# A change to a kernel

A Trainium2 kernel in raw Bass. Each change is traced through the code before it is run; then its result is given, and at the end why.

## The inputs

From the reference program:

~~~python
D_MODEL = 1024
BATCH = 1
SEQ = 512
DEPTH = 2
CHUNK = 64
N_MIXERS = 2
EPS = 1e-6
A_HEADS = 16
A_HEAD_DIM = 64
A_KV_HEADS = 2
A_GROUP = A_HEADS // A_KV_HEADS
A_WINDOW = 128
A_WINDOW_CHUNKS = A_WINDOW // CHUNK
ROPE_THETA = 500000.0
ROPE_DIM = A_HEAD_DIM // 4
A_Q_COLS = A_HEADS * A_HEAD_DIM
A_KV_COLS = A_KV_HEADS * A_HEAD_DIM
A_IN_COLS = A_Q_COLS + 2 * A_KV_COLS
R_HEADS = 4
R_QK_DIM = D_MODEL // R_HEADS
R_V_DIM = 2 * D_MODEL // R_HEADS
R_ROT_BASE = 10000.0
R_QK_COLS = R_HEADS * R_QK_DIM
R_V_COLS = R_HEADS * R_V_DIM
R_IN_COLS = 2 * R_QK_COLS + 2 * R_V_COLS
D_FF = 2816
CONV_WIDTH = 3
N_A_LAYERS = (DEPTH + 1) // 2
N_B_LAYERS = DEPTH // 2
kernel_name = "hybrid_swa_sink_retention_convffn"
_drawn_inputs = setup_inputs
def setup_inputs(seed: int = 0) -> dict:
    key = jax.random.key(seed)
    ks = jax.random.split(key, 14)
    f32 = jnp.float32
    def w(k, shape, fan_in):
        return jax.random.normal(k, shape, f32) * (fan_in ** -0.5)
    return {
        "x": jax.random.normal(ks[0], (BATCH, SEQ, D_MODEL), f32),
        "norm1_g": 1.0 + 0.02 * jax.random.normal(ks[1], (DEPTH, D_MODEL), f32),
        "norm2_g": 1.0 + 0.02 * jax.random.normal(ks[2], (DEPTH, D_MODEL), f32),
        "attn_w_qkv": w(ks[3], (N_A_LAYERS, D_MODEL, A_IN_COLS), D_MODEL),
        "attn_w_o": w(ks[4], (N_A_LAYERS, A_Q_COLS, D_MODEL), A_Q_COLS),
        "attn_q_gain": 1.0 + 0.02 * jax.random.normal(ks[5], (N_A_LAYERS, A_HEAD_DIM), f32),
        "attn_k_gain": 1.0 + 0.02 * jax.random.normal(ks[6], (N_A_LAYERS, A_HEAD_DIM), f32),
        "attn_sinks": 0.5 * jax.random.normal(ks[7], (N_A_LAYERS, A_HEADS), f32),
        "ret_w_in": w(ks[8], (N_B_LAYERS, D_MODEL, R_IN_COLS), D_MODEL),
        "ret_w_o": w(ks[9], (N_B_LAYERS, R_V_COLS, D_MODEL), R_V_COLS),
        "ffn_w_up": w(ks[10], (DEPTH, D_MODEL, 2 * D_FF), D_MODEL),
        "ffn_conv_w": w(ks[11], (DEPTH, CONV_WIDTH, 1, 2 * D_FF), CONV_WIDTH),
        "ffn_conv_b": 0.01 * jax.random.normal(ks[12], (DEPTH, 2 * D_FF), f32),
        "ffn_w_down": w(ks[13], (DEPTH, D_FF, D_MODEL), D_FF),
    }
def setup_inputs(seed=0):
    import zlib
    import numpy as np
    out = dict(_drawn_inputs(seed))
    spreads = {}
    factors = {'attn_q_gain': 8.0,
     'attn_k_gain': 8.0,
     'attn_sinks': 8.0,
     'ffn_conv_b': 4.667,
     'norm2_g': 2.923}
    for name, (base, spread) in spreads.items():
        noise = np.random.default_rng([zlib.crc32(name.encode()), seed]).standard_normal(out[name].shape)
        drawn = base * np.exp(spread * noise) if base else spread * noise
        out[name] = __import__('jax').numpy.asarray(drawn.astype(out[name].dtype))
    for name, factor in factors.items():
        out[name] = (out[name] * factor).astype(out[name].dtype)
    return out
~~~

## The kernel

This version passes the check below. Parts that the changes do not touch are left out, as marked.

~~~python
from contextlib import ExitStack
import numpy as np
import concourse.bass as bass
from concourse import mybir
F32 = mybir.dt.float32
F32R = mybir.dt.float32r
ALU = mybir.AluOpType
ACT = mybir.ActivationFunctionType
AX = mybir.AxisListType
P = 128
D = 1024
S = 512
KT = D // P
PT = S // P
EPS = 1e-6
CHUNK = 64
# ... lines 17 to 19 left out
A_SCALE = A_DH ** -0.5
# ... lines 21 to 26 left out
D_FF = 2816
FT = D_FF // P
UW = 2048
KVC = 256
KV_ACT = 2
WARM_COLS = 256
WARM_MMS = 4
HALF = S // 2
QUAD = UW // 4
T1, T4, T2, T3 = range(4)
# ... lines 37 to 44 stand in the diff
PAIR_Q = 1
PAIR_WO = 3
PAIR_UP = (5, 38)
PAIR_DN = (5 + FT // 2, 38 + FT // 2)
PAIR_RET = PAIR_DN[0] + DN_PAIRS
assert PAIR_RET == 22 and PAIR_RET + 4 * R_HEADS == PAIR_UP[1]
C_DMAS = 6
NORM_A, NORM_F0, NORM_R, NORM_F1 = range(4)
SQ_BASE = (0, KT, 2 * KT, 3 * KT + R_HEADS * RV_T)
SQ_HEAD = 3 * KT
XE_WH, XE_WO, XE_DN0 = 0, KT, 2 * KT
# ... lines 56 to 64 left out
XB = S // XT
CROSS_F0, CROSS_HEAD, CROSS_F1 = 0, 1, R_HEADS
ROW_F0, ROW_R, ROW_HEAD, ROW_F1 = 0, 1, 2, 1 + R_HEADS
def trunk(nc, x_first, xT, w_kv, w_q, w_ao, w_up0, w_dn0, w_ret, w_up1, w_dn1, conv, gain_col, gain_rot, sinks,
          ident_d, rot_a, rot_r, decay, root_mem, out):
    ctx = ExitStack()
    with ctx:
        def sb(name, shape, dt=F32, scope=ctx):
            return scope.enter_context(nc.sbuf_tensor(name, shape, dt))
        def sem(name):
            return ctx.enter_context(nc.semaphore(name))
# ... lines 76 to 81 stand in the diff
        w_hi = sb("w_hi", [P, 2, UW], F32R)
        w_lo = sb("w_lo", [P, 2, UW], F32R)
        ngain = sb("ngain", [P, GAINS])
        cvec = sb("cvec", [P, 2, FT, 8])
        ident = sb("ident", [P, P])
# ... lines 87 to 96 left out
        part = sb("part", [P, 4, XB])
        sel_r = sb("sel_r", [P, XT], F32R)
        part_r = sb("part_r", [P, 4, XB], F32R)
        ps = ctx.enter_context(nc.psum_tensor("ps", [P, 8, S], F32))
# ... lines 101 to 139 left out
        g_hi = sb("g_hi", [P, FT, S], F32R, scope=ffn)
        g_lo = sb("g_lo", [P, FT, S], F32R, scope=ffn)
# ... lines 142 to 177 left out
        tail_ok = sem("tail_ok")
# ... lines 179 to 184 left out
        w_loaded = [sem("w_loaded0"), sem("w_loaded1")]
        w_hi_ok, w_lo_ok, w_used = sem("w_hi_ok"), sem("w_lo_ok"), sem("w_used")
# ... lines 187 to 193 left out
        xe_ok = sem("xe_ok")
# ... lines 195 to 200 left out
        pool_step = sem("pool_step")
        kt_done, kt_ok, qt_done, qt_ok = (sem(n) for n in ("kt_done", "kt_ok", "qt_done", "qt_ok"))
        s_done, mx_ok, nm_ok, dm_ok, ex_ok, den_ok, rd_ok, pn_ok = (sem(n) for n in (
            "s_done", "mx_ok", "nm_ok", "dm_ok", "ex_ok", "den_ok", "rd_ok", "pn_ok"))
        nsink_ok = sem("nsink_ok")
        pz_ok = sem("pz_ok")
        pt_done, pt_ok, pv_done, ahi_ok, alo_ok = (sem(n) for n in (
            "pt_done", "pt_ok", "pv_done", "ahi_ok", "alo_ok"))
        u_ok, yb_ok, y1_ok, y_ok, ge_ok, gp_ok, ghi_ok, glo_ok = (sem(n) for n in (
            "u_ok", "yb_ok", "y1_ok", "y_ok", "ge_ok", "gp_ok", "ghi_ok", "glo_ok"))
        csr_ok, rt_ok, rot_ok, qhi_ok, qlo_ok, vhi_ok, vlo_ok = (sem(n) for n in (
            "csr_ok", "rt_ok", "rot_ok", "qhi_ok", "qlo_ok", "vhi_ok", "vlo_ok"))
        rs_done, pf_ok, phi_ok, plo_ok, gx_ok, sg_ok = (sem(n) for n in (
            "rs_done", "pf_ok", "phi_ok", "plo_ok", "gx_ok", "sg_ok"))
        o_done, on_ok, ot_ok, ohi_ok, olo_ok = (sem(n) for n in (
            "o_done", "on_ok", "ot_ok", "ohi_ok", "olo_ok"))
        ngain_ok, tf_ok, thi_ok, tlo_ok = (sem(n) for n in ("ngain_ok", "tf_ok", "thi_ok", "tlo_ok"))
        sum_ok, prod_done, mhi_ok, mlo_ok, ac_ok, cd_ok = (sem(n) for n in (
            "sum_ok", "prod_done", "mhi_ok", "mlo_ok", "ac_ok", "cd_ok"))
# ... lines 220 to 225 stand in the diff
            return PAIR_DN[layer] + n // 2, n % 2
        def down_group(layer, j):
            return DN_GROUPS * layer + j
        def down_form(f):
            if f == T2:
# ... lines 231 to 236 stand in the diff
            return td_sum[:, {T1: 0, T3: 1, T4: 2}[f], :, :]
        def value_forms(i):
            return ((0, wide(0)), (0, wide(1)), (1, wide(0)))[i]
        block = ctx.enter_context(nc.Block())
        def t_f32(f):
            return (sg[:, 0:2, :], sg[:, 2:4, :], sg[:, 0:2, :], pf[:, :, :])[f].rearrange("p a s -> p (a s)")
        def quad(q, q1=None):
            return slice(q * QUAD, (q + 1 if q1 is None else q1) * QUAD)
# ... lines 245 to 250 left out
        def q_sums(eng, n):
            if n % PT < PT - 1:
                eng.wait_ge(tile_done, TD_QKV + 3 * (n // PT + 1) + n % PT + 1)
            else:
                eng.wait_ge(w_used, 2 * (n // PT + 2))
# ... lines 256 to 264 left out
        KT_BANK, TT_BANK, PV_BANK = 2, 4, 5
# ... lines 266 to 268 left out
        def kv_load(eng, k):
            if k < KT:
                s, cols = kv_cols(k)
# ... lines 272 to 279 left out
        def _(sp):
            def load(src, pair, s, cols):
                sp.wait_ge(w_lo_ok, 2 * pair + s - 1)
                sp.dma_start(raw[:, s, 0:cols], src).then_inc(w_loaded[s], 16)
# ... lines 284 to 306 left out
            def spread(row, which, crossed=True):
                sp.wait_ge(row_ok, row + 1)
                if crossed:
                    sp.dma_start(root_mem.rearrange("t (c j) -> (t c) j", j=XT), root[:, 0:XT]).then_inc(row_out, 16)
                else:
                    sp.dma_start(root_mem, root[0:PT, :]).then_inc(row_out, 16)
                sp.wait_ge(row_out, 16 * row + 16)
                sp.dma_start(rbc[:, which, :],
                             root_mem.rearrange("t p -> (t p)").unsqueeze(0).to_broadcast([P, S])).then_inc(row_in, 16)
            def mlp(layer, w_up, w_dn):
                for j in range(2):
                    for s in range(2):
                        load(w_up[2 * j + s], PAIR_UP[layer] + j, s, UW)
                spread(ROW_F1 if layer else ROW_F0, 0)
                with sp.Fori(2, FT // 2) as j:
# ... lines 322 to 338 stand in the diff
            for s in range(2):
                load(w_ret[4 + s], PAIR_RET + 2, s, UW)
            for s in range(2):
                load_after_gates(w_ret[6 + s], PAIR_RET + 3, s, 0)
            with sp.Fori(0, R_HEADS - 1) as h:
                for i in range(4):
                    for s in range(2):
                        w_unit = rows(w_ret, 8 * h + 2 * (4 + i) + s)
# ... lines 347 to 355 left out
            for m in range(KT - 1):
                sp.wait_ge(xe_ok, XE_DN1 + m + 1)
                sp.dma_start(out[m], x[:, m, :]).then_inc(o_out, 16)
# ... lines 359 to 362 left out
        def _(act):
            for k in range(KV_ACT):
                kv_load(act, k)
            def split(pair, s, cols):
                act.wait_ge(w_loaded[s], 16 * (pair + 1))
                act.wait_ge(w_used, 2 * pair + s - 1)
                nc.scalar.activation(w_hi[:, s, 0:cols], raw[:, s, 0:cols], ACT.Copy).then_inc(w_hi_ok, 1)
            def hi_part(norm, m):
                nc.scalar.activation(h_hi[:, m, :], x[:, m, :], ACT.Copy,
                                     scale=gain[:, norm, m:m + 1]).then_inc(h_hi_ok, 1)
# ... lines 373 to 391 left out
            for k in range(KT):
                s, cols = kv_cols(k)
# ... lines 394 to 525 left out
            def mlp(layer, last_layer):
                up, dn = PAIR_UP[layer], PAIR_DN[layer]
                def up_pair(j, s, cols, first=False):
# ... lines 529 to 533 left out
                    for ab in range(2):
                        act.wait_ge(u_ok, 2 * f + ab + 1)
                        c = cvec[:, layer, bass.ds(i, 1), 4 * ab + 2:4 * ab + 4].rearrange("p o f -> p (o f)")
                        nc.scalar.activation(y[:, ab, :], u[:, ab, 2:S + 2], ACT.Identity,
                                             scale=c[:, 0:1], bias=c[:, 1:2]).then_inc(yb_ok, 1)
# ... lines 539 to 543 left out
                    nc.scalar.activation(g_hi[:, bass.ds(i, 1), :].rearrange("p o f -> p (o f)"), gp[:, :],
                                         ACT.Copy).then_inc(ghi_ok, 1)
                for s in range(2):
                    up_pair(0, s, UW, first=True)
                with act.Fori(1, FT // 2 - 1) as j:
                    for s in range(2):
                        up_pair(j, s, UW)
                for s in range(2):
                    up_pair(FT // 2 - 1, s, AW)
                def form_hi(f):
                    hi = down_form(f)[0]
# ... lines 555 to 590 stand in the diff
                    split(PAIR_RET, 1, UW)
            mlp(0, False)
            def split_summed(n, pair, s):
                act.wait_ge(sum_ok, 4 * n + 1)
                split(pair, s, UW)
            def mid_hi(n, s, i):
                act.wait_ge(prod_done, 6 * n + i + 1)
                act.wait_ge(sum_ok, 4 * n + i + 2)
                nc.scalar.activation(w_hi[:, s, quad(i)], raw[:, s, quad(i)], ACT.Copy).then_inc(mhi_ok, 1)
            def copy_c11(n, c, bank):
                act.wait_ge(prod_done, 6 * n + 2)
                nc.scalar.activation(c[:, 0, 0:HALF], ps[:, bank, HALF:S], ACT.Copy).then_inc(ac_ok, 1)
            def copy_lower(n, c, bank):
                act.wait_ge(prod_done, 6 * n + 4)
                nc.scalar.activation(c[:, 1, :], ps[:, bank + 1, :], ACT.Copy).then_inc(ac_ok, 1)
            def copy_c12(n, c, bank):
                act.wait_ge(prod_done, 6 * n + 5)
                nc.scalar.activation(c[:, 0, HALF:S], ps[:, bank, 0:HALF], ACT.Copy).then_inc(ac_ok, 1)
            def value_mid_hi(h, i):
                s, cols = value_forms(i)
# ... lines 611 to 617 left out
            def qkvg(h, first, final=False):
# ... lines 619 to 633 left out
                if first:
# ... lines 635 to 638 left out
                    for t in range(PT):
                        nc.scalar.activation(v_hi[:, t, :], ps[:, 4 + t, :], ACT.Copy,
                                             scale=rcol[:, 0, t:t + 1]).then_inc(vhi_ok, 1)
# ... lines 642 to 650 left out
                else:
# ... lines 652 to 661 left out
                    for a in range(2):
                        done = nc.scalar.activation(rt[:, 2 * a:2 * a + 2, HALF:S],
# ... lines 664 to 744 left out
        def _(dve):
            def split(pair, s, cols):
                dve.wait_ge(w_hi_ok, 2 * pair + s + 1)
                nc.vector.tensor_tensor(w_lo[:, s, 0:cols], raw[:, s, 0:cols], w_hi[:, s, 0:cols].bitcast(F32),
                                        ALU.subtract).then_inc(w_lo_ok, 1)
# ... lines 750 to 753 left out
            def lo_static(norm, m):
                lo_tile(norm, m, x[:, m, :], h_hi[:, m, :], h_lo[:, m, :], gain[:, norm, m:m + 1])
# ... lines 756 to 983 left out
            def mlp(layer, last_layer):
                up, dn = PAIR_UP[layer], PAIR_DN[layer]
                td = (TD_UP0, TD_UP1)[layer]
                def up_pair(j, s, cols, first=False):
# ... lines 988 to 1016 left out
                    nc.vector.tensor_tensor(g_lo[gi].rearrange("p o f -> p (o f)"), gp[:, :],
                                            g_hi[gi].rearrange("p o f -> p (o f)").bitcast(F32),
                                            ALU.subtract).then_inc(glo_ok, 1)
# ... lines 1020 to 1024 left out
                for s in range(2):
                    up_pair(FT // 2 - 1, s, AW)
                xe = (XE_DN0, XE_DN1)[layer]
                def form_lo(i, f):
                    hi, lo = down_form(f)
                    dve.wait_ge(fhi_ok, 4 * layer + i + 1)
                    if f == T2:
                        nc.vector.scalar_tensor_tensor(lo, down_sum(f), -1.0, hi.bitcast(F32), ALU.mult,
# ... lines 1033 to 1038 stand in the diff
                                            ALU.subtract).then_inc(dml_ok, 1)
                def add_part(dst, bank, cols, done):
                    nc.vector.tensor_tensor(dst, ps[:, bank, cols], dst, ALU.add).then_inc(done, 1)
# ... lines 1042 to 1048 stand in the diff
                    if j == 0:
                        for i, f in enumerate((T1, T4, T2, T3)):
                            form_lo(i, f)
# ... lines 1052 to 1102 stand in the diff
            def rotary(p, s, h, first=False):
                dve.wait_ge(w_used, 2 * p + s + 1)
                if first:
                    dve.wait_ge(csr_ok, 2)
                if s == 1:
# ... lines 1108 to 1113 left out
            def rotated_lo(h, s):
                for i in range(2):
                    n = 2 * s + i
                    dve.wait_ge(qhi_ok, 4 * h + n + 1)
                    nc.vector.tensor_tensor(qk_lo[:, n, :], rt[:, 2 * i, :], qk_hi[:, n, :].bitcast(F32),
                                            ALU.subtract).then_inc(qlo_ok, 1)
            def sum_first(n, pair, s):
                dve.wait_ge(w_loaded[s], 16 * (pair + 1))
# ... lines 1122 to 1136 left out
            def value_mid_lo(h, i):
                s, cols = value_forms(i)
# ... lines 1139 to 1166 left out
            def sub_lower(n, pair, s, c, bank):
                dve.wait_ge(w_used, 2 * pair + s + 1)
                low = c[:, 1, :].rearrange("p (a s) -> p a s", s=HALF)
                nc.vector.scalar_tensor_tensor(low, ps[:, bank, 0:HALF].unsqueeze(1).to_broadcast([P, 2, HALF]), -1.0,
                                               low, ALU.mult, ALU.subtract).then_inc(cd_ok, 1)
            def turned(f):
# ... lines 1173 to 1185 left out
                for k in range(KT // 2):
                    k1 = k + KT // 2
                    if f == 0:
                        last = nc.vector.scalar_tensor_tensor(dst[:, k, :], x[:, k, 0:HALF], gain[:, NORM_R, k:k + 1],
                                                              pf_half(k), ALU.mult, ALU.subtract)
                    elif f == 1:
                        last = nc.vector.scalar_tensor_tensor(dst[:, k, :], x[:, k1, HALF:S],
                                                              gain[:, NORM_R, k1:k1 + 1], pf_half(k), ALU.mult,
                                                              ALU.subtract)
                    elif f == 2:
                        last = nc.vector.scalar_tensor_tensor(dst[:, k, :], x[:, k, 0:HALF],
# ... lines 1197 to 1199 left out
                    else:
                        last = nc.vector.scalar_tensor_tensor(dst[:, k, :], x[:, k1, 0:HALF],
# ... lines 1202 to 1318 left out
                def gated(m):
                    dve.wait_ge(sq_ok, SQ_HEAD + 4 * h + m + 1)
                    dve.wait_ge(sg_ok, 4 * h + m + 1)
                    nc.vector.tensor_tensor(rt[:, m, :], ps[:, m, :], sg[:, m, :], ALU.mult).then_inc(on_ok, 1)
# ... lines 1323 to 1409 left out
        def _(pool):
            steps = [0]
            def step(ins):
                steps[0] += 1
                ins.then_inc(pool_step, 1)
                pool.wait_ge(pool_step, steps[0])
# ... lines 1416 to 1445 left out
            def token_sums(layer):
                def part(src, half, base):
                    return src[:, base:base + KB, half * HALF:(half + 1) * HALF].bitcast(F32)
                def ready(tiles):
                    pool.wait_ge(glo_ok, FT * layer + tiles)
                b11 = sq.rearrange("p a (b s) -> p (a b) s", s=HALF)
                b12 = down_sum(T2)
                t1, t3, t4 = (down_sum(f) for f in (T1, T3, T4))
                tt = nc.gpsimd.tensor_tensor
# ... lines 1455 to 1459 left out
                tt(t1, b11, b12, ALU.subtract).then_inc(fs_ok, 1)
                ready(2 * KB + 3)
                step(tt(t3, part(g_hi, 1, KB), b12, ALU.subtract))
                ready(2 * KB + 4)
                tt(t3, t3, part(g_lo, 1, KB), ALU.add).then_inc(fs_ok, 1)
                ready(2 * KB + 5)
                pool.wait_ge(fs_ok, 4 * layer + 2)
                tt(b12, b11, t3, ALU.add).then_inc(fs_ok, 1)
                ready(2 * KB + 6)
                pool.wait_ge(fs_ok, 4 * layer + 3)
# ... lines 1470 to 1475 stand in the diff
                    last = nc.gpsimd.tensor_tensor(rotg[:, i, cs, :, :], rota[:, cs, :, :],
                                                   grot[:, i, cs, :].unsqueeze(1).to_broadcast([P, PT, A_ROT]),
                                                   ALU.mult)
            step(last)
            pool.wait_ge(kvar_ok, 1)
# ... lines 1481 to 1595 left out
        def _(pe):
# ... lines 1597 to 1600 left out
            def weights(s, c0, c1):
                return w_hi[:, s, c0:c1], w_lo[:, s, c0:c1]
            def hidden(k, c0=0, c1=S):
                return h_hi[:, k, c0:c1], h_lo[:, k, c0:c1]
            def unit(pair, s):
                pe.wait_ge(w_lo_ok, 2 * pair + s + 1)
# ... lines 1607 to 1859 left out
            def product(dst, s, q, moving, start, first_k=0, last_k=KT // 2):
                for k in range(first_k, last_k):
                    c = q * QUAD + k * P
                    st, mv = weights(s, c, c + P), moving(k)
                    last = k == KT // 2 - 1
                    nc.tensor.matmul(dst, st[0], mv[0], start=start and k == 0, stop=False, skip_group_check=True)
                    nc.tensor.matmul(dst, st[0], mv[1], start=False, stop=False, skip_group_check=True)
                    done = nc.tensor.matmul(dst, st[1], mv[0], start=False, stop=last, skip_group_check=True)
                return done
            def mlp(layer):
                up, dn = PAIR_UP[layer], PAIR_DN[layer]
                norm = (NORM_F0, NORM_F1)[layer]
                def up_pair(j, s, first=False):
                    f = FT * layer + 2 * j + s
                    unit(up + j, s)
                    for ab in range(2):
# ... lines 1876 to 1892 left out
                        last.then_inc(w_used if ab else tile_done, 1)
                for s in range(2):
                    up_pair(0, s, first=True)
                with pe.Fori(1, FT // 2) as j:
                    for s in range(2):
                        up_pair(j, s)
                xe = (XE_DN0, XE_DN1)[layer]
                def formed(f):
                    hi, lo = down_form(f)
                    return lambda k: (hi[:, k, :], lo[:, k, :])
# ... lines 1903 to 1910 stand in the diff
                    for e in range(2):
                        pair, s = down_unit(layer, j, e)
                        unit(pair, s)
                        for k in range(KD):
                            t = 2 * KB + k
                            if j == 0 and e == 0 and (k == 0 or t >= FT - 4):
                                pe.wait_ge(glo_ok, FT * layer + (FT - 4 if k == 0 else t + 1))
                            st = weights(s, k * P, (k + 1) * P)
                            nc.tensor.matmul(ps[:, bank + e, :], st[0], g_hi[:, t, :], start=k == 0, stop=False,
                                             skip_group_check=True)
                            nc.tensor.matmul(ps[:, bank + e, :], st[0], g_lo[:, t, :], start=False, stop=False,
                                             skip_group_check=True)
                            last = nc.tensor.matmul(ps[:, bank + e, :], st[1], g_hi[:, t, :], start=False,
                                                    stop=k == KD - 1, skip_group_check=True)
                        last.then_inc(w_used, 1)
                    pair, s = down_unit(layer, j, 2)
                    unit(pair, s)
                    both = ps[:, bank + 2, 0:HALF]
                    product(both, s, 0, gated(0, 0), True).then_inc(dp_done, 1)
                    product(ps[:, bank, 0:HALF], s, 1, gated(0, KB), False).then_inc(dp_done, 1)
                    if j == 0:
                        pe.wait_ge(flo_ok, 4 * (layer + 1))
# ... lines 1933 to 1947 stand in the diff
            def turned(i):
                return lambda k: (tT_hi[:, i, k, :], tT_lo[:, i, k, :])
            def value_product(bank, c0, s, q, tokens, start):
                for j in range(2):
                    for k in range(KT // 2):
                        c = (q * KT // 2 + k) * HALF
                        st, mv = tokens(k), weights(s, c, c + HALF)
                        st = [part[:, j * P:(j + 1) * P] for part in st]
# ... lines 1956 to 1959 left out
                        done = nc.tensor.matmul(dst, st[1], mv[0], start=False, stop=last, skip_group_check=True)
                return done
            def left(bank):
                return ps[:, bank, 0:HALF]
            def right(bank):
                return ps[:, bank, HALF:S]
            def first_three(n, s, bank):
                product(left(bank), s, 0, pure(0, 0), True).then_inc(prod_done, 1)
# ... lines 1968 to 2100 left out
            def project(h, p):
                def part(s, e, first_k, last_k):
                    for k in range(first_k, last_k):
                        if s == 0 and e == 0:
                            pe.wait_ge(olo_ok, 4 * h + k + 1)
                        c = (e * RV_T + k) * P
                        done = mm3(ps[:, e, :], weights(s, c, c + P), (o_hi[:, k, :], o_lo[:, k, :]),
                                   k == 0, k == RV_T - 1)
                    return done
# ... lines 2110 to 2128 left out
        return (np.arange(S, dtype=np.float32)[:, None] * inv[None, :]).astype(np.float64)
# ... lines 2130 to 2139 left out
    return np.eye(P, dtype=np.float32), rot_a, rot_r, decay.astype(np.float32)
def kernel(x, norm1_g, norm2_g, attn_w_qkv, attn_w_o, attn_q_gain, attn_k_gain, attn_sinks,
# ... lines 2142 to 2156 left out
    def stationary(w, kt, per):
        n = w.shape[1] // P
        return w.reshape(kt, P, n // per, per, P).transpose(2, 1, 3, 0, 4).reshape(n // per, P, per * kt * P)
    wqkv = A(attn_w_qkv)[0]
    arrays["w_kv"] = c(moving(wqkv[:, D:], KVC).transpose(1, 0, 2).reshape(P, KT * KVC))
    arrays["w_q"] = c(np.concatenate([moving(wqkv[:, 0:S], S), moving(wqkv[:, S:D], S)]))
    wao = A(attn_w_o)[0].reshape(2, 4, P, 2, 4, P)
    arrays["w_ao"] = c(wao.transpose(0, 3, 2, 4, 1, 5).reshape(4, P, UW))
    for layer in range(2):
        wu = A(ffn_w_up)[layer].reshape(KT, P, 2, FT, P)
# ... lines 2167 to 2174 stand in the diff
    units = []
    for h in range(R_HEADS + 1):
        if h < R_HEADS:
            units += [stationary(wr[:, i * D + h * R_QK:i * D + (h + 1) * R_QK], KT, 2) for i in range(2)]
        if h > 0:
            units.append(stationary(wo[(h - 1) * R_V:h * R_V], RV_T, 4))
# ... lines 2181 to 2209 left out
~~~

## The check

Each version is built for the chip and then run in the instruction-level simulator with its race detector on. The run must end, and the outputs must be finite and agree with the reference within bounds. A version can fail by a data race, a semaphore race, a deadlock, NaN or inf, wrong values, a read of memory that it has not written, or a refusal by the build. The simulator fills memory that was never written with NaN and refuses most reads of bytes that still belong to an earlier tile.

## Change 1, to the kernel above

~~~diff
--- before.py
+++ after.py
@@ -37,8 +37,16 @@
 KB = KT // 2
 KD = FT - 2 * KB
 AW = KD * P
+KR = FT - 4 * KB
+RW = 2 * KR * P
 DN_GROUPS = KT // 2
 DN_PAIRS = 3 * DN_GROUPS // 2
+DOUBLE = ((False, True, True, False), (False, True, True, True))
+BLOCKS = [0]
+PRODUCTS = [0]
+for _double in DOUBLE[0] + DOUBLE[1]:
+    BLOCKS.append(BLOCKS[-1] + (2 if _double else 1))
+    PRODUCTS.append(PRODUCTS[-1] + (12 if _double else 6))
 GAINS = 4 * KT
 FRONT = 2 * GAINS
 PAIR_KV = 0
@@ -76,6 +84,10 @@
         gain_x = sb("gain_x", [P, FRONT + KT * S])
         gain = gain_x[:, FRONT - GAINS:FRONT].rearrange("p (n k) -> p n k", k=KT)
         x = gain_x[:, FRONT:FRONT + KT * S].rearrange("p (k s) -> p k s", s=S)
+        hs = ExitStack()
+        sb("hs_h", [P, KT, S], scope=hs)
+        h_sum = sb("h_sum", [P, KT, S], scope=hs)
+        hs.close()
         h_hi = sb("h_hi", [P, KT, S], F32R)
         h_lo = sb("h_lo", [P, KT, S], F32R)
         raw = sb("raw", [P, 2, UW])
@@ -220,6 +232,7 @@
         vs_ok, vp_done, vmh_ok, vml_ok, va_ok, vd_ok = (sem(n) for n in (
             "vs_ok", "vp_done", "vmh_ok", "vml_ok", "va_ok", "vd_ok"))
         fs_ok, fhi_ok, flo_ok = sem("fs_ok"), sem("fhi_ok"), sem("flo_ok")
+        ns_ok, nhi_ok, nlo_ok = sem("ns_ok"), sem("nhi_ok"), sem("nlo_ok")
         ds_ok, dp_done, dmh_ok, dml_ok, dx_ok = (sem(n) for n in ("ds_ok", "dp_done", "dmh_ok", "dml_ok", "dx_ok"))
         def down_unit(layer, j, i):
             n = 3 * j + i
@@ -231,6 +244,17 @@
                 return g_hi[:, 0:KB, HALF:S], g_lo[:, 0:KB, HALF:S]
             i = {T1: 0, T3: 1, T4: 2}[f]
             return td_hi[:, i, :, :], td_lo[:, i, :, :]
+        def down_cols(layer, j, i):
+            if DOUBLE[layer][j]:
+                return UW if i else RW
+            return UW if i == 2 else AW
+        def next_blocks(src, f):
+            i = {T1: 0, T3: 1, T4: 2, T2: 3}[f]
+            return src[:, 2 * i:2 * i + 2, :].rearrange("p k (a s) -> p (k a) s", s=HALF)
+        def next_form(f):
+            return next_blocks(h_hi, f), next_blocks(h_lo, f)
+        def next_sum(f):
+            return next_blocks(h_sum, f)
         def down_sum(f):
             if f == T2:
                 return g_sum[:, 0:KB, HALF:S]
@@ -322,17 +346,23 @@
                     for s in range(2):
                         load(rows(w_up, 2 * j + s), PAIR_UP[layer] + j, s, UW)
                 for j in range(DN_GROUPS):
+                    n = BLOCKS[down_group(layer, j)]
                     for i in range(3):
                         pair, s = down_unit(layer, j, i)
-                        if i == 1 and j > 0:
-                            sp.wait_ge(dml_ok, 3 * down_group(layer, j))
-                            sp.dma_start(raw[:, s, 0:AW], w_dn[3 * j + i][:, 0:AW]).then_inc(w_loaded[s], 16)
+                        cols = down_cols(layer, j, i)
+                        unit = w_dn[3 * j + i][:, 0:cols]
+                        if j > 0 and i == 1:
+                            load_after_blocks(unit, s, cols, n)
+                        elif j > 0 and i == 0 and DOUBLE[layer][j - 1]:
+                            load_after_blocks(unit, s, cols, n - 1)
                         else:
-                            load(w_dn[3 * j + i][:, 0:UW if i == 2 else AW], pair, s, UW if i == 2 else AW)
+                            load(unit, pair, s, cols)
+            def load_after_blocks(src, s, cols, n):
+                sp.wait_ge(dml_ok, 3 * n)
+                sp.dma_start(raw[:, s, 0:cols], src).then_inc(w_loaded[s], 16)
             mlp(0, w_up0, w_dn0)
             load(w_ret[0], PAIR_RET, 0, UW)
-            sp.wait_ge(dml_ok, 3 * DN_GROUPS)
-            sp.dma_start(raw[:, 1, :], w_ret[1]).then_inc(w_loaded[1], 16)
+            load_after_blocks(w_ret[1], 1, UW, BLOCKS[DN_GROUPS])
             for s in range(2):
                 load(w_ret[2 + s], PAIR_RET + 1, s, UW)
             spread(ROW_R, 0, crossed=False)
@@ -555,36 +585,63 @@
                     act.wait_ge(fs_ok, 4 * layer + {T1: 1, T3: 2, T4: 4, T2: 4}[f])
                     nc.scalar.activation(hi, down_sum(f), ACT.Copy,
                                          scale=-1.0 if f == T2 else 1.0).then_inc(fhi_ok, 1)
-                def down_mid_hi(n, s, i):
-                    act.wait_ge(dp_done, 6 * n + i + 1)
+                def next_hi(f):
+                    act.wait_ge(ns_ok, 4 * layer + {T1: 1, T3: 3, T2: 4, T4: 4}[f])
+                    nc.scalar.activation(next_form(f)[0], next_sum(f), ACT.Copy,
+                                         scale=-1.0 if f == T2 else 1.0).then_inc(nhi_ok, 1)
+                def down_mid_hi(n, s, i, products):
+                    act.wait_ge(dp_done, products)
                     act.wait_ge(ds_ok, 4 * n + i + 2)
                     nc.scalar.activation(w_hi[:, s, quad(i)], raw[:, s, quad(i)], ACT.Copy).then_inc(dmh_ok, 1)
                 def next_operand(m):
                     act.wait_ge(xe_ok, XE_DN0 + m + 1)
                     hi_part(NORM_R, m)
                     square(SQ_BASE[NORM_R], m, x[:, m, :])
+                def split_following(j):
+                    if j + 1 < DN_GROUPS:
+                        split(*down_unit(layer, j + 1, 0), down_cols(layer, j + 1, 0))
+                    elif not last_layer:
+                        split(PAIR_RET, 0, UW)
                 def down(j):
-                    n = down_group(layer, j)
+                    g = down_group(layer, j)
+                    n, done = BLOCKS[g], PRODUCTS[g]
                     if j == 0:
                         act.wait_ge(glo_ok, FT * (layer + 1))
                         for f in (T1, T4, T2, T3):
                             form_hi(f)
                     else:
-                        if not last_layer:
-                            next_operand(2 * j - 2)
-                            next_operand(2 * j - 1)
                         split(*down_unit(layer, j, 1), AW)
+                        act.wait_ge(xe_ok, XE_DN0 + 2 * j)
+                        for m in range(2 * j):
+                            next_operand(m)
                     act.wait_ge(ds_ok, 4 * n + 1)
                     pair, s = down_unit(layer, j, 2)
                     split(pair, s, UW)
-                    if j + 1 < DN_GROUPS:
-                        split(*down_unit(layer, j + 1, 0), AW)
-                    elif not last_layer:
-                        split(PAIR_RET, 0, UW)
+                    if j == 0:
+                        next_hi(T1)
+                    split_following(j)
                     for i in range(3):
-                        down_mid_hi(n, s, i)
+                        down_mid_hi(n, s, i, done + i + 1)
+                    if j == 0:
+                        next_hi(T3)
+                        next_hi(T4)
+                        next_hi(T2)
+                def down_double(j):
+                    g = down_group(layer, j)
+                    n, done = BLOCKS[g], PRODUCTS[g]
+                    (pair_a, a), (pair_b, b) = down_unit(layer, j, 1), down_unit(layer, j, 2)
+                    act.wait_ge(ds_ok, 4 * n + 1)
+                    split(pair_a, a, UW)
+                    act.wait_ge(ds_ok, 4 * (n + 1) + 1)
+                    split(pair_b, b, UW)
+                    for i in range(3):
+                        down_mid_hi(n, a, i, done + i + 1)
+                    down_mid_hi(n + 1, b, 0, done + 5)
+                    split_following(j)
+                    down_mid_hi(n + 1, b, 1, done + 9)
+                    down_mid_hi(n + 1, b, 2, done + 9)
                 for j in range(DN_GROUPS):
-                    down(j)
+                    (down_double if DOUBLE[layer][j] else down)(j)
                 if not last_layer:
                     next_operand(KT - 2)
                     next_operand(KT - 1)
@@ -1033,6 +1090,32 @@
                                                        ALU.subtract).then_inc(flo_ok, 1)
                     else:
                         nc.vector.tensor_tensor(lo, down_sum(f), hi.bitcast(F32), ALU.subtract).then_inc(flo_ok, 1)
+                def next_lo(i, f):
+                    hi, lo = next_form(f)
+                    dve.wait_ge(nhi_ok, 4 * layer + i + 1)
+                    if f == T2:
+                        nc.vector.scalar_tensor_tensor(lo, next_sum(f), -1.0, hi.bitcast(F32), ALU.mult,
+                                                       ALU.subtract).then_inc(nlo_ok, 1)
+                    else:
+                        nc.vector.tensor_tensor(lo, next_sum(f), hi.bitcast(F32), ALU.subtract).then_inc(nlo_ok, 1)
+                def block_first(n, pair, s):
+                    dve.wait_ge(w_loaded[s], 16 * (pair + 1))
+                    nc.vector.tensor_tensor(raw[:, s, quad(2)], raw[:, s, quad(2)], raw[:, s, quad(3)],
+                                            ALU.add).then_inc(ds_ok, 1)
+                def block_others(n, pair, s):
+                    dve.wait_ge(w_lo_ok, 2 * pair + s + 1)
+                    nc.vector.tensor_tensor(raw[:, s, quad(0)], raw[:, s, quad(0)], raw[:, s, quad(2)],
+                                            ALU.add).then_inc(ds_ok, 1)
+                    dve.wait_ge(ds_ok, 4 * n + 2)
+                    nc.vector.tensor_tensor(raw[:, s, quad(1)], raw[:, s, quad(1)], raw[:, s, quad(0)],
+                                            ALU.add).then_inc(ds_ok, 1)
+                    nc.vector.tensor_tensor(raw[:, s, quad(2)], raw[:, s, quad(0)], raw[:, s, quad(3)],
+                                            ALU.subtract).then_inc(ds_ok, 1)
+                def split_following(j):
+                    if j + 1 < DN_GROUPS:
+                        split(*down_unit(layer, j + 1, 0), down_cols(layer, j + 1, 0))
+                    elif not last_layer:
+                        split(PAIR_RET, 0, UW)
                 def down_mid_lo(n, s, i):
                     dve.wait_ge(dmh_ok, 3 * n + i + 1)
                     nc.vector.tensor_tensor(w_lo[:, s, quad(i)], raw[:, s, quad(i)], w_hi[:, s, quad(i)].bitcast(F32),
@@ -1042,7 +1125,8 @@
                 def sub_part(dst, bank, cols, done):
                     nc.vector.tensor_tensor(dst, dst, ps[:, bank, cols], ALU.subtract).then_inc(done, 1)
                 def down(j):
-                    n = down_group(layer, j)
+                    g = down_group(layer, j)
+                    n, done = BLOCKS[g], PRODUCTS[g]
                     bank = 0 if j % 2 else 4
                     x1, x2 = x[:, 2 * j, :], x[:, 2 * j + 1, :]
                     left, right = slice(0, HALF), slice(HALF, S)
@@ -1052,51 +1136,87 @@
                     else:
                         split(*down_unit(layer, j, 1), AW)
                     pair, s = down_unit(layer, j, 2)
-                    dve.wait_ge(w_loaded[s], 16 * (pair + 1))
-                    nc.vector.tensor_tensor(raw[:, s, quad(2)], raw[:, s, quad(2)], raw[:, s, quad(3)],
-                                            ALU.add).then_inc(ds_ok, 1)
+                    block_first(n, pair, s)
                     split(pair, s, UW)
-                    dve.wait_ge(w_lo_ok, 2 * pair + s + 1)
-                    nc.vector.tensor_tensor(raw[:, s, quad(0)], raw[:, s, quad(0)], raw[:, s, quad(2)],
-                                            ALU.add).then_inc(ds_ok, 1)
-                    dve.wait_ge(ds_ok, 4 * n + 2)
-                    nc.vector.tensor_tensor(raw[:, s, quad(1)], raw[:, s, quad(1)], raw[:, s, quad(0)],
-                                            ALU.add).then_inc(ds_ok, 1)
-                    nc.vector.tensor_tensor(raw[:, s, quad(2)], raw[:, s, quad(0)], raw[:, s, quad(3)],
-                                            ALU.subtract).then_inc(ds_ok, 1)
-                    dve.wait_ge(dp_done, 6 * n + 1)
+                    block_others(n, pair, s)
+                    if j == 0:
+                        next_lo(0, T1)
+                    dve.wait_ge(dp_done, done + 1)
                     add_part(x1[:, left], bank + 2, left, dx_ok)
-                    if j + 1 < DN_GROUPS:
-                        split(*down_unit(layer, j + 1, 0), AW)
-                    elif not last_layer:
-                        split(PAIR_RET, 0, UW)
+                    split_following(j)
                     for i in range(3):
                         down_mid_lo(n, s, i)
-                    dve.wait_ge(dp_done, 6 * n + 3)
+                    dve.wait_ge(dp_done, done + 3)
                     add_part(x1[:, right], bank + 3, left, dx_ok)
                     sub_part(x2[:, right], bank + 3, left, dx_ok)
-                    dve.wait_ge(dp_done, 6 * n + 5)
-                    dve.wait_ge(dx_ok, 5 * n + 2)
+                    dve.wait_ge(dp_done, done + 5)
+                    dve.wait_ge(dx_ok, 5 * g + 2)
                     add_part(x1[:, right], bank + 2, left, dx_ok)
-                    dve.wait_ge(dp_done, 6 * n + 4)
-                    dve.wait_ge(dx_ok, 5 * n + 3)
+                    dve.wait_ge(dp_done, done + 4)
+                    dve.wait_ge(dx_ok, 5 * g + 3)
                     add_part(x2, bank + 1, slice(0, S), dx_ok)
-                    dve.wait_ge(dp_done, 6 * n + 6)
-                    dve.wait_ge(dx_ok, 5 * n + 4)
+                    dve.wait_ge(dp_done, done + 6)
+                    dve.wait_ge(dx_ok, 5 * g + 4)
                     add_part(x1, bank, slice(0, S), xe_ok)
                     dve.wait_ge(w_used, 2 * pair + s + 1)
-                    dve.wait_ge(dx_ok, 5 * n + 5)
+                    dve.wait_ge(dx_ok, 5 * g + 5)
                     if last_layer and j == DN_GROUPS - 1:
                         sub_part(x2[:, left], bank + 2, left, xe_ok)
                         sub_part(x2[:, right], bank + 2, left, tail_ok)
                     else:
                         nc.vector.tensor_tensor(x2[:, left], x2[:, left], ps[:, bank + 2, left], ALU.subtract)
                         sub_part(x2[:, right], bank + 2, left, xe_ok)
-                    if not last_layer:
-                        lo_static(NORM_R, 2 * j)
-                        lo_static(NORM_R, 2 * j + 1)
+                    if not last_layer and j == DN_GROUPS - 1:
+                        for m in range(KT):
+                            lo_static(NORM_R, m)
+                def down_double(j):
+                    g = down_group(layer, j)
+                    n, done = BLOCKS[g], PRODUCTS[g]
+                    (pair_a, a), (pair_b, b) = down_unit(layer, j, 1), down_unit(layer, j, 2)
+                    bank = 0 if j % 2 else 4
+                    x1, x2 = x[:, 2 * j, :], x[:, 2 * j + 1, :]
+                    left, right = slice(0, HALF), slice(HALF, S)
+                    block_first(n, pair_a, a)
+                    split(pair_a, a, UW)
+                    if j == 1:
+                        next_lo(1, T3)
+                        next_lo(2, T4)
+                        next_lo(3, T2)
+                    block_others(n, pair_a, a)
+                    block_first(n + 1, pair_b, b)
+                    split(pair_b, b, UW)
+                    block_others(n + 1, pair_b, b)
+                    down_mid_lo(n, a, 0)
+                    dve.wait_ge(dp_done, done + 5)
+                    add_part(x1[:, left], bank + 2, left, dx_ok)
+                    down_mid_lo(n, a, 1)
+                    down_mid_lo(n, a, 2)
+                    dve.wait_ge(dp_done, done + 6)
+                    add_part(x1[:, right], bank + 3, left, dx_ok)
+                    sub_part(x2[:, right], bank + 3, left, dx_ok)
+                    for i in range(3):
+                        down_mid_lo(n + 1, b, i)
+                    split_following(j)
+                    dve.wait_ge(dp_done, done + 10)
+                    dve.wait_ge(dx_ok, 5 * g + 3)
+                    add_part(x2, bank + 1, slice(0, S), dx_ok)
+                    dve.wait_ge(dp_done, done + 11)
+                    dve.wait_ge(dx_ok, 5 * g + 4)
+                    nc.vector.tensor_tensor(x1[:, right], ps[:, bank + 2, left], x1[:, right], ALU.add)
+                    nc.vector.tensor_tensor(x2[:, left], x2[:, left], ps[:, bank + 2, left], ALU.subtract)
+                    sub_part(x2[:, right], bank + 2, left, dx_ok)
+                    dve.wait_ge(dp_done, done + 12)
+                    dve.wait_ge(dx_ok, 5 * g + 5)
+                    add_part(x1, bank, slice(0, S), xe_ok)
+                    dve.wait_ge(w_used, 2 * pair_b + b + 1)
+                    if last_layer and j == DN_GROUPS - 1:
+                        sub_part(x2[:, left], bank + 3, right, xe_ok)
+                        sub_part(x2[:, right], bank + 3, right, tail_ok)
+                    else:
+                        nc.vector.tensor_tensor(x2[:, left], x2[:, left], ps[:, bank + 3, right], ALU.subtract)
+                        sub_part(x2[:, right], bank + 3, right, xe_ok)
                 for j in range(DN_GROUPS):
-                    down(j)
+                    (down_double if DOUBLE[layer][j] else down)(j)
                 if not last_layer:
                     split(PAIR_RET, 1, UW)
             mlp(0, False)
@@ -1470,6 +1590,22 @@
                 step(tt(t4, part(g_hi, 0, KB), b12, ALU.subtract))
                 ready(2 * KB + 7)
                 tt(t4, t4, part(g_lo, 0, KB), ALU.add).then_inc(fs_ok, 1)
+                base = 2 * KB
+                b12 = next_sum(T2)
+                t1, t3, t4 = (next_sum(f) for f in (T1, T3, T4))
+                ready(base + 2 * KB)
+                pool.wait_ge(fs_ok, 4 * layer + 4)
+                step(tt(b11, part(g_hi, 0, base), part(g_lo, 0, base), ALU.add))
+                pool.wait_ge(w_used, 2 * PAIR_DN[layer])
+                step(tt(b12, part(g_hi, 1, base), part(g_lo, 1, base), ALU.add))
+                tt(t1, b11, b12, ALU.subtract).then_inc(ns_ok, 1)
+                step(tt(t3, part(g_hi, 1, base + KB), b12, ALU.subtract))
+                tt(t3, t3, part(g_lo, 1, base + KB), ALU.add).then_inc(ns_ok, 1)
+                pool.wait_ge(ns_ok, 4 * layer + 2)
+                tt(b12, b11, t3, ALU.add).then_inc(ns_ok, 1)
+                pool.wait_ge(ns_ok, 4 * layer + 3)
+                step(tt(t4, part(g_hi, 0, base + KB), b12, ALU.subtract))
+                tt(t4, t4, part(g_lo, 0, base + KB), ALU.add).then_inc(ns_ok, 1)
             pool.wait_ge(c_in, 16 * C_DMAS)
             for i in range(2):
                 for cs in range(2):
@@ -1903,8 +2039,61 @@
                 def gated(half, base):
                     cols = slice(half * HALF, (half + 1) * HALF)
                     return lambda k: (g_hi[:, base + k, cols], g_lo[:, base + k, cols])
+                def next_formed(f):
+                    hi, lo = next_form(f)
+                    return lambda k: (hi[:, k, :], lo[:, k, :])
+                def down_double(j):
+                    g = down_group(layer, j)
+                    n = BLOCKS[g]
+                    bank = 0 if j % 2 else 4
+                    if j >= 2:
+                        pe.wait_ge(xe_ok, xe + 2 * (j - 1))
+                    (pair_a, a), (pair_b, b) = down_unit(layer, j, 1), down_unit(layer, j, 2)
+                    pair, s = down_unit(layer, j, 0)
+                    unit(pair, s)
+                    for e in range(2):
+                        for k in range(KR):
+                            t = 4 * KB + k
+                            st = weights(s, (e * KR + k) * P, (e * KR + k + 1) * P)
+                            nc.tensor.matmul(ps[:, bank + e, :], st[0], g_hi[:, t, :], start=k == 0, stop=False,
+                                             skip_group_check=True)
+                            nc.tensor.matmul(ps[:, bank + e, :], st[0], g_lo[:, t, :], start=False, stop=False,
+                                             skip_group_check=True)
+                            last = nc.tensor.matmul(ps[:, bank + e, :], st[1], g_hi[:, t, :], start=False,
+                                                    stop=k == KR - 1, skip_group_check=True)
+                    last.then_inc(w_used, 1)
+                    c11, c12 = ps[:, bank, 0:HALF], ps[:, bank, HALF:S]
+                    c21, both = ps[:, bank + 1, 0:HALF], ps[:, bank + 2, 0:HALF]
+                    two, low = ps[:, bank + 3, 0:HALF], ps[:, bank + 3, HALF:S]
+                    unit(pair_a, a)
+                    product(both, a, 0, gated(0, 0), True).then_inc(dp_done, 1)
+                    product(c11, a, 1, gated(0, KB), False).then_inc(dp_done, 1)
+                    product(two, a, 2, formed(T1), True).then_inc(dp_done, 1)
+                    product(c21, a, 3, formed(T4), False).then_inc(dp_done, 1)
+                    unit(pair_b, b)
+                    product(both, b, 0, gated(0, 2 * KB), False).then_inc(dp_done, 1)
+                    if j == 1:
+                        pe.wait_ge(nlo_ok, 4 * (layer + 1))
+                    product(two, b, 2, next_formed(T1), False).then_inc(dp_done, 1)
+                    pe.wait_ge(dml_ok, 3 * n + 1)
+                    pe.wait_ge(dx_ok, 5 * g + 1)
+                    product(both, a, 0, formed(T2), False).then_inc(dp_done, 1)
+                    pe.wait_ge(dml_ok, 3 * n + 2)
+                    product(c12, a, 1, gated(1, KB), False).then_inc(dp_done, 1)
+                    pe.wait_ge(dml_ok, 3 * n + 3)
+                    pe.wait_ge(dx_ok, 5 * g + 3)
+                    product(low, a, 2, formed(T3), True).then_inc(w_used, 1)
+                    product(c11, b, 1, gated(0, 3 * KB), False).then_inc(dp_done, 1)
+                    product(c21, b, 3, next_formed(T4), False).then_inc(dp_done, 1)
+                    pe.wait_ge(dml_ok, 3 * (n + 1) + 1)
+                    product(both, b, 0, next_formed(T2), False).then_inc(dp_done, 1)
+                    pe.wait_ge(dml_ok, 3 * (n + 1) + 2)
+                    product(c12, b, 1, gated(1, 3 * KB), False).then_inc(dp_done, 1)
+                    pe.wait_ge(dml_ok, 3 * (n + 1) + 3)
+                    product(low, b, 2, next_formed(T3), False).then_inc(w_used, 1)
                 def down(j):
-                    n = down_group(layer, j)
+                    g = down_group(layer, j)
+                    n = BLOCKS[g]
                     bank = 0 if j % 2 else 4
                     if j >= 2:
                         pe.wait_ge(xe_ok, xe + 2 * (j - 1))
@@ -1933,15 +2122,15 @@
                     product(ps[:, bank + 3, 0:HALF], s, 2, formed(T1), True).then_inc(dp_done, 1)
                     product(ps[:, bank + 1, 0:HALF], s, 3, formed(T4), False).then_inc(dp_done, 1)
                     pe.wait_ge(dml_ok, 3 * n + 1)
-                    pe.wait_ge(dx_ok, 5 * n + 1)
+                    pe.wait_ge(dx_ok, 5 * g + 1)
                     product(both, s, 0, formed(T2), False).then_inc(dp_done, 1)
                     pe.wait_ge(dml_ok, 3 * n + 2)
                     product(ps[:, bank, HALF:S], s, 1, gated(1, KB), False).then_inc(dp_done, 1)
                     pe.wait_ge(dml_ok, 3 * n + 3)
-                    pe.wait_ge(dx_ok, 5 * n + 4)
+                    pe.wait_ge(dx_ok, 5 * g + 4)
                     product(both, s, 2, formed(T3), False).then_inc(w_used, 1)
                 for j in range(DN_GROUPS):
-                    down(j)
+                    (down_double if DOUBLE[layer][j] else down)(j)
             mlp(0)
             def pure(half, base):
                 return lambda k: hidden(base + k, half * HALF, (half + 1) * HALF)
@@ -2167,8 +2356,15 @@
         wu_arr = c(wu.transpose(3, 1, 2, 0, 4).reshape(FT, P, UW))
         wd = A(ffn_w_down)[layer].reshape(FT, P, DN_GROUPS, 2, P)
         wd_arr = np.zeros((DN_GROUPS, 3, P, UW), np.float32)
-        wd_arr[:, 0:2, :, 0:AW] = wd[2 * KB:].transpose(2, 3, 1, 0, 4).reshape(DN_GROUPS, 2, P, AW)
-        wd_arr[:, 2] = wd[:2 * KB].transpose(2, 1, 3, 0, 4).reshape(DN_GROUPS, P, UW)
+        for j in range(DN_GROUPS):
+            two = wd[:, :, j]
+            if DOUBLE[layer][j]:
+                wd_arr[j, 0, :, 0:RW] = two[4 * KB:].transpose(1, 2, 0, 3).reshape(P, RW)
+                wd_arr[j, 1] = two[:2 * KB].transpose(1, 2, 0, 3).reshape(P, UW)
+                wd_arr[j, 2] = two[2 * KB:4 * KB].transpose(1, 2, 0, 3).reshape(P, UW)
+            else:
+                wd_arr[j, 0:2, :, 0:AW] = two[2 * KB:].transpose(2, 1, 0, 3).reshape(2, P, AW)
+                wd_arr[j, 2] = two[:2 * KB].transpose(1, 2, 0, 3).reshape(P, UW)
         wd_arr = wd_arr.reshape(3 * DN_GROUPS, P, UW)
         arrays[f"w_up{layer}"], arrays[f"w_dn{layer}"] = wu_arr, wd_arr
     wr, wo = A(ret_w_in)[0], A(ret_w_o)[0]
~~~

### Trace

1. Hunks in order:
- Constants: KR = 22 - 16 = 6, RW = 1536, `DOUBLE`, `BLOCKS` = 0,1,3,5,6,7,9,11,13, `PRODUCTS` = 0,6,18,30,36,42,54,66,78.
- SBUF: `hs_h` and `h_sum` are allocated and closed ahead of `h_hi` and `h_lo`.
- Semaphores `ns_ok`, `nhi_ok`, `nlo_ok`; helpers `down_cols`, `next_blocks`, `next_form`, `next_sum`.
- SP: widths, `load_after_blocks`.
- ACT: `next_hi`, renumbered `down`, `down_double`; `next_operand` delayed.
- DVE: `next_lo`, block helpers, `down_double`; `lo_static` delayed.
- Pool: a second set of sums in `sq` and `h_sum`.
- PE: `down_double`, banks bank to bank+3.
- Host: layout of `wd_arr`.

2. Aliasing. Both pairs are [P, 8, 512] of 4-byte elements, so with scoped allocation `h_sum` lies under `h_lo`, and the peak does not grow. `next_blocks` gives [P, 4, 256] from tiles 2i and 2i+1; the merge (k a) has step 256, and four forms fill eight tiles. Is `h_lo` still being read by the up projection? The first write to `h_sum` follows `pool.wait_ge(w_used, 2 * PAIR_DN[layer])`, 32 or 98, which is every unit through pair 15 or 48. `h_hi` is written by `next_hi` after `ns_ok`, hence after the same wait. Closed.

3. Pool sums. `ready(16)` covers tiles 8 to 15. `b11` in `sq` is rewritten after `fs_ok` 4*layer+4, past all first-block reads. Increments of `ns_ok`: t1 = 1, t3 = 2, T2 = 3, t4 = 4. Rewriting `b12` waits for 2; t4 waits for 3. ACT takes T3 at 3, after Pool has read it, and T2 at 4, after t4 has read it. `next_lo` writes `h_lo` over the same elements of `h_sum` only after `nhi_ok`, in place at equal addresses. Its order T1, T3, T4, T2 is that of `next_hi`. PE waits for `nlo_ok` 4 or 8 before the first `next_formed`. Every byte of `h_sum` is written before a read.

4. SP loads, layer 0, units n = 3j+i, slot n%2. j=1: n=3 follows n=1 (plain load); n=4 follows the block unit n=2 and waits for `dml_ok` 3; n=5 follows n=3. j=2: n=6 follows block n=4 (block 1) and waits 3*(3-1) = 6; n=7 follows block n=5 and waits 9; n=8 follows n=6. j=3: n=9 waits 12 for block 3, n=10 waits 15 for block 4, n=11 is plain. `w_ret[1]` waits 3*`BLOCKS[4]` = 18; `w_ret[0]` waits `w_lo_ok` 43, which is unit n=10. Layer 1 repeats this with base 6. Each raw slot is free when loaded, and `dml_ok` follows `dmh_ok`, so ACT's reads are covered too.

5. `dp_done` in PE's `down_double`: both a0 = 1, c11 a1 = 2, two a2 = 3, c21 a3 = 4, both b0 = 5, two b2 = 6, both T2 a0 = 7, c12 a1 = 8, then low a2 gives `w_used`, c11 b1 = 9, c21 b3 = 10, both T2 b0 = 11, c12 b1 = 12, low b2 gives `w_used`. Twelve matches `PRODUCTS`; with the remainder, three `w_used` match three units.
ACT overwrites a's quads 0, 1, 2 after done+1, +2, +3, their first uses. b's quad 0 goes after done+5, quad 1 after done+9, and quad 2, used at 6, also after done+9. All are safe.

6. PSUM. Does `low` with start=True damage `two`, in the same bank+3? The Trainium skill's PSUM page says that the flag clears bits over the bank and leaves data. `two` is complete at 6 and never extended later, and PE waits for `dx_ok` 5g+3, both DVE reads of it. Bank+2 is read at 5; PE's next write waits for 5g+1. Bank+1 is read after 10, its last write. Bank+2 is read after 11, bank after 12, bank+3 after `w_used` of b; none is written later in the group. Group j=2 returns to bank 4 after xe+2 and j=3 to bank 0 after xe+4, and the last read in each group carries or precedes that increment. No collision.

7. Arithmetic. The passing form yields, with P1 = A11·B11: x1 left gets P1, x1 right gets P1+P6+P5, x2 gets -(P1+P6+P7), x2 right also -P5, and bank and bank+1 are added. In the double form `both` at 5 is P1a+P1b, into x1 left. `two` at 6 is P5a+P5b, into x1 right and out of x2 right. `both` at 11 is P1+P6 of both blocks, added to x1 right and subtracted from both halves of x2. `low` is P7a+P7b, subtracted from x2. That equals the single form summed over both blocks. Second-block operands are tiles 8-11 left, 12-15 left, 12-15 right; the remainder is tiles 16-21. Signs of T2 use scale -1 in `next_hi` and -sum - hi in `next_lo`, as for the first block.

8. DVE order on x. `dx_ok` increments: x1 left 1, x1 right 2, x2 right 3, x2 4, x2 right 5, so five per group, matching 5*g. x1 right is updated again after 5g+4, and x2 after 5g+3. The x2 left update without increment precedes the fifth increment on the same in-order engine, and 5g+5 is awaited before its next update. `x1` final adds follow the same wait. Two `xe_ok` per group hold, also in the last of layer 1, where the second is on the left half and `tail_ok` is on the right half, as before.

9. Deadlock in `down_double`? ACT: split a after ds 4n+1, split b after 4(n+1)+1, which DVE gives after `block_others(a)`. That needs only `w_lo_ok` of a. In j=1 DVE waits for `nhi_ok` 2..4, issued by ACT at the end of `down(0)`. ACT's `split_following`, between mid b0 and b1, needs `w_used` of a: PE needs `dml_ok` 3n+3 and `dx_ok` 5g+3, both given by DVE before it waits for mid b. Its load needs `dml_ok` 3(n+1), also before. In `down(0)`, `next_hi(T1)` needs only Pool, whose waits concern the finished up phase. No cycle.

10. Delayed operands. In layer 0, j=3, ACT waits for xe 22 before writing `h_hi` tiles 0-5; 22 follows DVE's wait for `w_used` of group 2's b, PE's last read of the forms. DVE writes `h_lo` only after group 3. Could six squares in a row block on the small `sq`? The body of `square` and its consumer are left out. The printed PE and DVE down code consumes none of them, and earlier the squares were already made between groups, so a consumer there could not have depended on the end of the down loop. The visible code shows no cycle. Pool's last read of `b11` is before `ns_ok` 4, awaited by ACT in `down(0)`.

11. Host layout. Double: `two[16:]` becomes [P, 2, 6, P], giving 1536 columns, matching `(e * KR + k) * P`. The 8-tile parts become [P, 2, 8, P], i.e. quads A11, A12, A21, A22. The single branch equals the old transposes for each j. `down_cols` gives RW, UW, UW or AW, AW, UW, and all three engines' widths agree with it.

12. Weighing: no fault is found. The riskiest access is Pool's write of `h_sum` over `h_lo`, closed by `pool.wait_ge(w_used, 2 * PAIR_DN[layer])`; next is `low` beside `two` in bank+3, closed by `dx_ok` 5g+3. What remains open is the unprinted consumer of `sq`. The forecast is a pass.

Verdict before the run: it passes the check (chance of passing: 81 in 100).

### Result

The version passed the check. It also gave the right result on a Trainium2 chip.

## Why change 1 passed

A near version failed with a data race:

~~~text
RaceCondition: Single-core race (core 0)
WRITE(h_lo) without proper synchronization with prior op READ(h_sum) which is Pool instruction #109, but this WRITE is only synchronized with Pool instructions through #108.
Prior Instruction I-4095 :  PL TensorTensor wait:S[ns_ok]>=2 out=[dt.float32@h_sum_set+3072:[[4096, 128], [1, 1024]]] in=[dt.float32@sq_set:[[1024, 128], [1, 1024]], dt.float32@h_sum_set+1024:[[4096, 128], [1, 1024]]] op=AluOpType.add  update:S[ns_ok]++1
[cut]
~~~

From that version to this one:

~~~diff
--- before.py
+++ after.py
@@ -587,5 +587,5 @@
                                          scale=-1.0 if f == T2 else 1.0).then_inc(fhi_ok, 1)
                 def next_hi(f):
-                    act.wait_ge(ns_ok, 4 * layer + {T1: 1, T3: 2, T2: 3, T4: 4}[f])
+                    act.wait_ge(ns_ok, 4 * layer + {T1: 1, T3: 3, T2: 4, T4: 4}[f])
                     nc.scalar.activation(next_form(f)[0], next_sum(f), ACT.Copy,
                                          scale=-1.0 if f == T2 else 1.0).then_inc(nhi_ok, 1)
@@ -620,11 +620,11 @@
                     if j == 0:
                         next_hi(T1)
-                        next_hi(T3)
                     split_following(j)
                     for i in range(3):
                         down_mid_hi(n, s, i, done + i + 1)
                     if j == 0:
+                        next_hi(T3)
+                        next_hi(T4)
                         next_hi(T2)
-                        next_hi(T4)
                 def down_double(j):
                     g = down_group(layer, j)
@@ -1142,5 +1142,4 @@
                     if j == 0:
                         next_lo(0, T1)
-                        next_lo(1, T3)
                     dve.wait_ge(dp_done, done + 1)
                     add_part(x1[:, left], bank + 2, left, dx_ok)
@@ -1181,6 +1180,7 @@
                     split(pair_a, a, UW)
                     if j == 1:
-                        next_lo(2, T2)
-                        next_lo(3, T4)
+                        next_lo(1, T3)
+                        next_lo(2, T4)
+                        next_lo(3, T2)
                     block_others(n, pair_a, a)
                     block_first(n + 1, pair_b, b)
~~~

The second block's sums live in `h_sum`, under `h_lo`, so a form's low part may be written only after Pool has read that form's sum for the last time. Pool makes t3 (`ns_ok` 2), reads it in `tt(b12, b11, t3, ALU.add)` (3), then reads `b12` to make t4 (4). DVE's `next_lo` overwrites the sums and waits only for `nhi_ok`. The order against Pool therefore has to come through ACT's `act.wait_ge(ns_ok, 4 * layer + {T1: 1, T3: 3, T2: 4, T4: 4}[f])`. That dependency rule comes from the code and the message.

The near version let T3 go at 2. Its message names the Pool add that waits for `ns_ok` 2, reads `h_sum_set+1024` (block 1, T3), writes `+3072` (block 3, T2) and gives the third increment. A write of `h_lo` was ordered only through the Pool instruction before it. The message does not print the writer, but the code leaves `next_lo(1, T3)`: it overwrites that block, and in the near version it stood in `down(0)`, behind `nhi_ok` 2 and so behind `ns_ok` 2 alone.

T2 at 3 was too low taken alone against t4's read of `b12`, but its write was already ordered: `next_lo(2, T2)` stood after DVE's `split(pair_a, a, UW)`, whose `w_hi_ok` count ACT gives only after `next_hi(T4)` has waited for `ns_ok` 4. For T3 the new threshold 3 closes the gap. The new call order, T1, T3, T4, T2 in both ACT and DVE, keeps the `nhi_ok` counts matched to the forms. The move of `next_lo(1, T3)` behind that same `split` also orders it after `ns_ok` 4, so the repair covers the T3 write twice.

The trace in hindsight. The forecast was right. Step 3 decided it: it found that T3 is taken at 3, "after Pool has read it", and T2 at 4, after t4 has read it. The near version lacked both thresholds, and the T3 one is the one its message bears on.

Step 9 is false where it says "That needs only `w_lo_ok` of a": `block_others` also waits for `ds_ok` 4n+2, and `block_first` for b waits for `w_loaded`. Both are met by earlier work, so its finding of no cycle stands.

Step 12 names the `w_used` wait as the closest risk, while the near version failed at the `ns_ok` thresholds. Step 10 rested on left-out lines for `square` and the consumer of `sq`; the pass settles that doubt for the check.

To carry over. Where a low part is written in place over a sum from which another engine still derives further sums, trace the threshold before the overwrite to the last read of that sum, not to the increment that made it.
